# A change to a kernel

A Trainium2 kernel in raw Bass for eight cores. Each change is traced through the code before it is run; then its result is given, and at the end why.

## The inputs

From the reference program:

~~~python
D_MODEL = 1024
BATCH = 2
SEQ = 8192
DEPTH = 1
MIX_WIDTH = D_MODEL
HEAD_DIM = 64
ATTN_WIDTH = MIX_WIDTH // 2
CONV_DIM = MIX_WIDTH - ATTN_WIDTH
N_Q_HEADS = ATTN_WIDTH // HEAD_DIM
N_KV_HEADS = 2
GQA_GROUP = N_Q_HEADS // N_KV_HEADS
KV_WIDTH = N_KV_HEADS * HEAD_DIM
N_CONV_GROUPS = CONV_DIM // HEAD_DIM
WINDOW = 128
BLOCK = 128
CONV_WIDTH = 3
NUM_BUCKETS = 32
MAX_DISTANCE = 128
D_FF = 2816
EPS = 1e-6
IN_SPLITS = (ATTN_WIDTH, ATTN_WIDTH + KV_WIDTH, ATTN_WIDTH + 2 * KV_WIDTH,
             ATTN_WIDTH + 2 * KV_WIDTH + CONV_DIM,
             ATTN_WIDTH + 2 * KV_WIDTH + 2 * CONV_DIM)
IN_COLS = ATTN_WIDTH + 2 * KV_WIDTH + 3 * CONV_DIM
kernel_name = "hymba_swa_sink_shortconv_macaron_t5bias"
def setup_inputs(seed: int = 0) -> dict:
    key = jax.random.key(seed)
    ks = jax.random.split(key, 20)
    f32 = jnp.float32
    def nrm(k, shape, scale):
        return jax.random.normal(k, shape, f32) * scale
    def gain(k, shape):
        return 1.0 + 0.02 * jax.random.normal(k, shape, f32)
    L = DEPTH
    return {
        "x": nrm(ks[0], (BATCH, SEQ, D_MODEL), 1.0),
        "rel_bias_table": nrm(ks[1], (NUM_BUCKETS, N_Q_HEADS), 0.5),
        "ffn1_norm": gain(ks[2], (L, D_MODEL)),
        "ffn1_w_gate": nrm(ks[3], (L, D_MODEL, D_FF), D_MODEL ** -0.5),
        "ffn1_w_up": nrm(ks[4], (L, D_MODEL, D_FF), D_MODEL ** -0.5),
        "ffn1_w_down": nrm(ks[5], (L, D_FF, D_MODEL), D_FF ** -0.5),
        "mix_norm": gain(ks[6], (L, D_MODEL)),
        "w_in": nrm(ks[7], (L, D_MODEL, IN_COLS), D_MODEL ** -0.5),
        "conv_w": nrm(ks[8], (L, CONV_WIDTH, CONV_DIM), CONV_WIDTH ** -0.5),
        "attn_sinks": nrm(ks[9], (L, N_Q_HEADS), 0.5),
        "attn_out_norm": gain(ks[10], (L, ATTN_WIDTH)),
        "conv_out_norm": gain(ks[11], (L, CONV_DIM)),
        "w_out": nrm(ks[12], (L, MIX_WIDTH, D_MODEL), MIX_WIDTH ** -0.5),
        "ffn2_norm": gain(ks[13], (L, D_MODEL)),
        "ffn2_w_gate": nrm(ks[14], (L, D_MODEL, D_FF), D_MODEL ** -0.5),
        "ffn2_w_up": nrm(ks[15], (L, D_MODEL, D_FF), D_MODEL ** -0.5),
        "ffn2_w_down": nrm(ks[16], (L, D_FF, D_MODEL), D_FF ** -0.5),
        "final_norm": gain(ks[17], (D_MODEL,)),
    }
~~~

## The kernel

This version passes the check below. Parts that the changes do not touch are left out, as marked.

~~~python
import math
import numpy as np
import concourse.bass as bass
import concourse.mybir as mybir
from concourse.bass_utils import run_bass_kernel_spmd
from contextlib import ExitStack
F32 = mybir.dt.float32
BF16 = mybir.dt.bfloat16
AF = mybir.ActivationFunctionType
ALU = mybir.AluOpType
D = 1024
SEQ = 8192
# ... lines 13 to 15 left out
NSLOT = 6
NPAIR = 11
NJ = (4, 4, 3)
J0 = (0, 4, 8)
EPS = 1e-6
NSQ = 6
G_FFN1, G_MIX, G_FFN2, G_FINAL, G_CONVN, G_CONVW = 0, 8, 16, 24, 32, 36
NGCOL = 48
# ... lines 24 to 43 left out
HALO_BANK = (5, 0, 5, 2)
CONV_STEPS = tuple(enumerate(((0, 1), (1, 0), (1, 1), (2, 0), (2, 1), (3, 0), (3, 1)), 3))
SPLIT_C = ((0, 3), (1, 4), (2, 5))
SPLIT_B = ((0, 3), (1, 4), (0, 3))
SPLIT_F = ((6, 7), (2, 5), (6, 7))
PLAIN_BANK = {(0, 0): ((0, 3), (1, 4)), (0, 1): ((2, 5), (0, 6)), (1, 0): ((1, 4), (3, 6)), (1, 1): ((0, 5), (2, 1))}
# ... lines 50 to 52 left out
def down_entry(st, f, dp, jg):
    return PER_HALF * st + (NFFN + NMIX) * (f - 1) + 2 * NPAIR + 3 * dp + jg
def mix_entry(st, i):
    return PER_HALF * st + NFFN + i
def down_bank(dp, P):
    if (dp, P) == (0, 3):
        return 4
    return 3 * (dp % 2) + {1: 0, 2: 0, 6: 1, 7: 1, 4: 1, 5: 2, 3: 2}[P]
def down_rows(st, f):
    return [("m" if f == 1 else "f", st, t, o) for o, t in (ROWS_LAST if (st, f) == (1, 2) else ROWS)]
def row_twos(st, f):
    rows = down_rows(st, f)
    return [(rows[a], rows[b]) for a, b in (TWOS_LAST if (st, f) == (1, 2) else TWOS)]
def summed_rows(st, f):
    rows, twos = down_rows(st, f), row_twos(st, f)
# ... lines 68 to 74 left out
    for st in range(2):
# ... lines 76 to 106 left out
    def did(self, eng, *name):
        self.count[eng] += 1
        if self.known:
            assert self.value[(eng,) + name] == self.count[eng], name
        else:
            assert (eng,) + name not in self.value, name
            self.value[(eng,) + name] = self.count[eng]
        return self.sems[eng], 1
    def also(self, eng, *name):
        self.value[(eng,) + name] = self.count[eng]
    def at(self, eng, *name):
        if not self.known:
            return self.sems[eng], 1
        return self.sems[eng], self.value[(eng,) + name]
class Counting:
    def then_inc(self, sem, n):
        return self
    def wait_ge(self, sem, n):
        return self
# ... lines 126 to 133 left out
    def wait_ge(self, sem, n):
        if self.met.get(id(sem), 0) < n:
            self.met[id(sem)] = n
            self.eng.wait_ge(sem, n)
class Mem:
    def __init__(self, nc):
        self.nc = nc
        self.at = 16512
# ... lines 142 to 148 left out
    def overlay(self, es, *makers):
# ... lines 150 to 155 left out
        es.enter_context(self.nc.sbuf_tensor("ov%d" % at0, [128, (top - at0) // 4], F32))
        self.at = top
def build_program():
# ... lines 159 to 163 left out
    gains_d = nc.dram_tensor("gains", [128, NGCOL], F32, kind="ExternalInput").ap()
# ... lines 165 to 171 left out
    with ExitStack() as es:
        M = Mem(nc)
        gains = M.take(es, "gains_sb", [128, NGCOL], F32)
# ... lines 175 to 177 left out
        ones = M.take(es, "ones_sb", [128, 128], BF16)
# ... lines 179 to 186 left out
        W = [M.take(es, "w%d_sb" % i, [128, 7, 512], BF16) for i in range(NSLOT)]
# ... lines 188 to 220 left out
        X, MIX, CONV, EB, MK = [None] * 2, [None] * 2, [None] * 2, [None] * 2, [None] * 2
# ... lines 222 to 243 left out
        hq, ht, T, qT, kT = ns["hq"], ns["ht"], ns["T"], ns["qT"], ns["kT"]
        A, ah, p1b, u2, u3, sl, sq = ns["a"], ns["ah"], ns["p1"], ns["u2"], ns["u3"], ns["sl"], ns["sq"]
# ... lines 246 to 248 left out
        psall = es.enter_context(nc.psum_tensor("psall", [128, 8, 512], F32))
        ps = [psall[:, i, :] for i in range(8)]
        marks = Marks({name: es.enter_context(nc.semaphore(name)) for name in
                       ("tensor_result", "scalar_result", "vector_result", "gpsimd_result")})
        did, at = marks.did, marks.at
        PE, ACT, DVE, POOL = "tensor_result", "scalar_result", "vector_result", "gpsimd_result"
# ... lines 255 to 259 left out
        gains_landed, gattn_landed, sinks_landed, halo_landed, ident_landed, xh_landed = [
            es.enter_context(nc.semaphore(n + "_landed")) for n in ("gains", "gattn", "sinks", "halo", "ident", "xh")]
        def landed(n):
            return w_landed[n % NSLOT], 16 * (n // NSLOT + 1)
# ... lines 264 to 268 left out
        def h_row(kc, t, c0=0, c1=512):
# ... lines 270 to 314 left out
        NAMES = [mixer_ring(st) for st in range(2)]
# ... lines 316 to 325 left out
        def out_free(st, t, o):
# ... lines 327 to 331 left out
            last = [n for n in NAMES[st] if ring_bank(st, *n) == r][-1]
            return mix_taken(st, last)
        def rs_of(what, st, t):
            if t == "h":
                return rs[2]
            return rs[{"1": (0, 1), "m": (0, 1), "c": (2, 0), "2": (1, 2), "f": (2, 3) if st == 0 else (0, 1)}[what][t]]
        SQ = squared_rows()
        SQ_AT = {name: i for i, name in enumerate(SQ)}
        SECOND = {b: a for st in range(2) for f in (1, 2) for a, b in row_twos(st, f)}
# ... lines 341 to 344 left out
        def sl_free(st, f, *name):
# ... lines 346 to 348 left out
            old = silus(st, f)[i - 2]
# ... lines 350 to 352 left out
        def released(n):
# ... lines 354 to 367 left out
            dp, jg = divmod(i - 2 * NPAIR, 3)
            return PE, "down", st, f, dp, 4, jg
        def tensor(pe):
            pw = Waits(pe)
            def ones_row(name):
                what, st, t, o = name
                rows = [n for n in (summed_rows(st, 1 if what == "m" else 2) if what in "mf" else SQ) if n[:3] == name[:3]]
# ... lines 375 to 389 left out
            def first_norm(t, part=range(8)):
# ... lines 391 to 393 left out
                for i in part:
                    kc = FIRST_ROWS[0 if t == 0 else 1][i]
                    pw.wait_ge(*at(ACT, "sqx", t, kc))
                    inst = pe.matmul(ps[7][:, 0:n], lhsT=ones[:], rhs=h_row(kc, t), start=(i == 0), stop=(i == 7))
# ... lines 398 to 401 left out
            def product(st, f, j, c, P, bank, start):
# ... lines 403 to 413 left out
                for k in range(4):
                    if P <= 3:
                        pw.wait_ge(*at(DVE, "h", st, str(f), 1 if P == 3 else 0, k if P == 1 else 4 + k))
                    inst = pe.matmul(ps[bank], lhsT=w[:, wi, k * 128:(k + 1) * 128], rhs=hb[:, q, k, :],
                                     start=(start and k == 0), stop=(k == 3), skip_group_check=not start)
                inst.then_inc(*did(PE, "gu", st, f, j, c, P))
            def plain_row(j, t, fh, c, i):
# ... lines 421 to 423 left out
                inst = pe.matmul(ps[PLAIN_BANK[(j, t)][fh][c]], lhsT=W[n % NSLOT][:, 2 * fh + kc // 4, kc % 4 * 128:(kc % 4 + 1) * 128],
# ... lines 425 to 454 left out
            def halo_gu(j):
                pw.wait_ge(*(at(DVE, "ah", j - 1 if j > 2 else 0) if j > 1 else at(ACT, "rs", 0, "1", "h")))
                for c in range(2):
                    n = gu_entry(0, 1, j, c)
                    pw.wait_ge(*landed(n))
                    for fh in range(2):
                        c0 = (c * 2 + fh) * 128
                        for kc in range(8):
                            pw.wait_ge(*at(DVE, "h", 0, "1", "h", kc))
                            inst = pe.matmul(ps[halo_bank(j)][:, c0:c0 + 128],
# ... lines 465 to 480 left out
            def lead_split(st, f):
                def one(j, c):
                    bank = SPLIT_C[j][c]
                    if f == 2:
                        pw.wait_ge(*at(DVE, "xout", st, 1, {0: 4, 1: 5, 2: 6, 3: 7, 4: 2, 5: 3}[bank]))
                    else:
                        pw.wait_ge(*at(DVE, "xadd", 0, 2, *{0: (2, 2), 1: (2, 4), 2: (2, 3), 3: (3, 2), 4: (3, 4), 5: (3, 3)}[bank]))
                    product(st, f, j, c, 1, bank, True)
                def two(j, c):
# ... lines 490 to 561 left out
            def down_halo(dp):
                if dp == 0:
                    pw.wait_ge(*at(DVE, "add2", 0, 1, NPAIR - 1, 1))
                else:
                    pw.wait_ge(*at(DVE, "xadd", 0, 1, *((0, 2), (1, 3), (2, 3))[dp - 1]))
                pw.wait_ge(*at(DVE, "ah", NPAIR - 1))
                for half in range(2):
                    for jg in range(3):
                        n = down_entry(0, 1, dp, jg)
                        pw.wait_ge(*landed(n))
                        for k in range(NJ[jg]):
                            for fh in range(2):
                                j = J0[jg] + k
                                inst = pe.matmul(ps[HALO_BANK[dp]][:, half * 128:(half + 1) * 128],
                                                 lhsT=W[n % NSLOT][:, 2 * half + fh, k * 128:(k + 1) * 128], rhs=ah[:, 2 * j + fh, :],
                                                 start=(j == 0 and fh == 0), stop=(j == NPAIR - 1 and fh == 1))
                inst.then_inc(*did(PE, "down_halo", dp))
            def halo_norm():
                pw.wait_ge(*at(DVE, "xadd", 0, 1, 2, 2))
                for kc in range(8):
# ... lines 582 to 587 stand in the diff
                pre = [("1", 1, t, o) for t in range(2) for o in range(8)]
                top = NPAIR - 1
                for i, (dp, P) in enumerate(DOWN_LAST if last else DOWN):
                    bank = down_bank(dp, P)
                    if P == 1:
                        pw.wait_ge(*(at(ACT, "s0", st, f, top), at(DVE, "mul", st, f, top, 0), at(DVE, "xadd", st, f, 0, 2),
# ... lines 594 to 602 left out
                            pw.wait_ge(*at(DVE, "xhalo", dp - 1))
                    elif P == 3:
                        pw.wait_ge(*(at(DVE, "xadd", st, f, dp, 5) if dp else at(DVE, "mul", st, f, top, 2)))
                    elif P == 7:
                        pw.wait_ge(*at(DVE, "xadd", st, f, dp, 6))
                    else:
# ... lines 609 to 614 stand in the diff
                            pw.wait_ge(*landed(n))
                        else:
                            pw.wait_ge(*at(DVE, "w", n, wi))
                        if P <= 3:
                            pw.wait_ge(*at(DVE, "mul", st, f, J0[jg] + NJ[jg] - 1, {1: 1, 2: 3, 3: 2}[P]))
                        else:
                            pw.wait_ge(*at(DVE, "T", st, f, P, jg))
                        for k in range(NJ[jg]):
                            j = J0[jg] + k
                            rhs = A[:, j, {1: 1, 2: 3, 3: 2, 7: 0}[P], :] if P in (1, 2, 3, 7) else T[:, {6: 0, 5: 1, 4: 2}[P], j, :]
                            inst = pe.matmul(ps[bank], lhsT=W[n % NSLOT][:, wi, k * 128:(k + 1) * 128], rhs=rhs,
                                             start=(start and j == 0), stop=(j == NPAIR - 1), skip_group_check=not start)
                        if P == 4 or jg == 2:
                            inst.then_inc(*did(PE, "down", st, f, dp, P, jg))
# ... lines 629 to 632 left out
                    if (st, f) == (0, 2):
                        for _ in range(PRESTAT.get(i, 0)):
                            ones_row(pre.pop(0))
                    if f == 1 and i == len(DOWN) - 1:
                        continue
# ... lines 638 to 645 stand in the diff
                    pw.wait_ge(*landed(n))
                    pw.wait_ge(*at(DVE, "h", st, "m", t, kc))
                    inst = pe.matmul(ps[bank], lhsT=chunk(n, c, kc), rhs=h_row(kc, t), start=(kc == 0), stop=(kc == 7))
                    if kc == 7:
                        inst.then_inc(*did(PE, "proj", st, *stop_name))
# ... lines 651 to 654 left out
                def values(t, bank):
                    nb = 1 if t == "h" else 4
                    pw.wait_ge(*landed(m[0]))
                    for j in range(nb):
                        for kc in range(8):
                            pw.wait_ge(*at(DVE, "h", st, "m", t, kc))
                            inst = pe.matmul(ps[bank][:, j * 128:(j + 1) * 128], lhsT=h_row(kc, t, j * 128, (j + 1) * 128),
                                             rhs=chunk(m[0], 1, kc), start=(kc == 0), stop=(kc == 7))
                    inst.then_inc(*did(PE, "proj", st, "v", t))
# ... lines 664 to 681 left out
                def halo_kv():
                    pw.wait_ge(*at(DVE, "xadd", 0, 1, 3, 4))
                    for kc in range(8):
                        pw.wait_ge(*at(DVE, "h", 0, "m", "h", kc))
                        inst = pe.matmul(ps[4][:, 0:128], lhsT=chunk(m[0], 0, kc), rhs=hh[:, kc, :], start=(kc == 0), stop=(kc == 7))
                    inst.then_inc(*did(PE, "proj", 0, "k", "h"))
                    pw.wait_ge(*at(ACT, "rs", 0, "m", 1))
                    values("h", 7)
                def scores(lb, jc):
# ... lines 691 to 706 left out
                    for kv in range(2):
                        inst = pe.matmul(ps[6 * jc + kv].rearrange("p (c q) -> p c q", c=4),
                                         lhsT=kT[kv * 64:(kv + 1) * 64, block * 128:(block + 1) * 128],
                                         rhs=qT[kv * 64:(kv + 1) * 64, 0:4, lb * 128:(lb + 1) * 128], start=True, stop=True)
                    inst.then_inc(*did(PE, "scores", st, lb, jc))
                def weighted(lb):
# ... lines 713 to 717 left out
                    for kv in range(2):
                        for c in range(4):
                            for jc in range(2):
                                inst = pe.matmul(ps[6 + kv][:, c * 65:(c + 1) * 65],
                                                 lhsT=pT[:, lb % 2, jc * 2 + kv, c * 128:(c + 1) * 128],
                                                 rhs=vaug[:, lb + jc, kv, 0:65], start=(jc == 0), stop=(jc == 1))
                    inst.then_inc(*did(PE, "weighted", st, lb))
                def turned(lb):
                    bank = ring_bank(st, "mx", lb)
# ... lines 727 to 729 left out
                    for c in range(4):
                        inst = pe.matmul(ps[bank][:, c * 128:(c + 1) * 128], lhsT=anb[:, lb % 2, c * 128:(c + 1) * 128],
                                         rhs=identb[:], start=True, stop=True)
                    inst.then_inc(*did(PE, "turned", st, lb))
                def conv_halo(i):
                    bank = ring_bank(st, "hx", i)
                    pw.wait_ge(*at(*ring_free(st, "hx", i)))
                    pw.wait_ge(*landed(m[2 + i]))
                    for c in range(2):
                        for kc in range(8):
                            pw.wait_ge(*at(DVE, "h", 0, "m", "h", kc))
                            inst = pe.matmul(ps[bank][:, c * 256:c * 256 + 2], lhsT=chunk(m[2 + i], c, kc), rhs=hh[:, kc, 126:128],
                                             start=(kc == 0), stop=(kc == 7))
                    inst.then_inc(*did(PE, "proj", 0, "hx", i))
                def conv_taps(i, t):
                    bank = ring_bank(st, "y", i, t)
                    pw.wait_ge(*at(ACT, "tap", st, i, t))
                    pw.wait_ge(*at(DVE, "diag", i))
                    for r in (1, 2):
                        inst = pe.matmul(ps[bank], lhsT=diag[:, i * 2 + r - 1, :], rhs=cuT[:, i, t * 512 + r:t * 512 + r + 512],
                                         start=False, stop=(r == 2), skip_group_check=True)
                    inst.then_inc(*did(PE, "taps", st, i, t))
                def conv_stat(t):
# ... lines 753 to 755 left out
                    for i in range(4):
                        inst = pe.matmul(ps[6 + t], lhsT=ones[:], rhs=hq[:, t, i, :], start=(i == 0), stop=(i == 3))
                    inst.then_inc(*did(PE, "stat", st, "c", t))
                def out_half(t, o, half):
                    n, c = m[6 + o // 3], o % 3
                    bank = out_bank(t, o)
                    pw.wait_ge(*landed(n))
# ... lines 763 to 771 stand in the diff
                        inst.then_inc(*did(PE, "out", st, t, o))
                first_tile()
                if st == 0:
                    halo_kv()
                if st == 0:
                    conv_halo(0)
# ... lines 778 to 826 left out
            def ffn(st, f):
# ... lines 828 to 831 left out
                for j in range(2 if (st, f) == (0, 1) else 0, NPAIR):
# ... lines 833 to 841 left out
        def scalar(act):
# ... lines 843 to 845 left out
            def first_squares(t):
                for kc in FIRST_ROWS[0 if t == 0 else 1]:
# ... lines 848 to 851 left out
                    src = xh[:, kc, :] if t == "h" else X[0][:, t, kc, :]
                    act.activation(out=h_row(kc, t), in_=src, func=AF.Square).then_inc(*did(ACT, "sqx", t, kc))
            def square(name):
                what, st, t, o = name
                i = SQ_AT[name]
                if i >= NSQ:
                    old = SQ[i - NSQ]
                    aw.wait_ge(*(at(DVE, "two", *SECOND[old]) if old in SECOND else at(PE, "ones", *old)))
                if what == "2":
                    aw.wait_ge(*at(DVE, "xout", st, t, o))
                elif what == "1":
                    aw.wait_ge(x_landed[8 + t], 64)
# ... lines 864 to 869 stand in the diff
                               bias=epst[:, 0:1]).then_inc(*did(ACT, "ln", st, what, t))
                aw.wait_ge(*at(ACT, "ln", st, what, t))
                act.activation(out=rs_of(what, st, t)[:, 0:n], in_=ps[bank][:, 0:n], func=AF.Exp,
                               scale=-0.5).then_inc(*did(ACT, "rs", st, what, t))
            def last_row(what, st, t):
                return [n for n in (summed_rows(st, 1 if what == "m" else 2) if what in "mf" else SQ) if n[:3] == (what, st, t)][-1]
            def row_roots(what, st, t):
                roots(st, what, t, 6 + t, 512, 1.0 / D, "ones", *last_row(what, st, t))
            def gate(st, f, name, bank, summed):
# ... lines 879 to 882 left out
                return act.activation(out=sl_of(st, f, *name)[:], in_=ps[bank], func=AF.Silu)
# ... lines 884 to 952 left out
            def put_down(st, f, dp):
                aw.wait_ge(*at(PE, "down", st, f, dp, 1, 2))
                aw.wait_ge(*(at(ACT, "s1", st, f, NPAIR - 1), at(DVE, "xadd", st, f, 0, 3), at(DVE, "xadd", st, f, 0, 4),
# ... lines 956 to 958 left out
            def halo_squares():
                aw.wait_ge(*at(DVE, "xhalo", 3))
                for kc in range(8):
                    act.activation(out=hh[:, kc, :], in_=xh[:, kc, :], func=AF.Square).then_inc(*did(ACT, "sqm", kc))
            def down(st, f):
                rows = down_rows(st, f)
                what = "m" if f == 1 else "f"
# ... lines 966 to 979 left out
                for name in rows[:7]:
                    square(name)
                put_down(st, f, 2)
                for name in rows[7:10]:
                    square(name)
                if (st, f) == (1, 2):
                    put_down(st, f, 3)
# ... lines 987 to 994 stand in the diff
                put_down(st, f, 3)
                square(rows[11])
                if (st, f) == (0, 1):
                    halo_squares()
                square(rows[12])
                if (st, f) == (0, 1):
                    roots(0, "m", "h", 0, 128, 1.0 / D, "stat", "m", "h")
                square(rows[13])
                row_roots(what, st, 0)
                for name in rows[14:]:
                    square(name)
                if f == 1:
                    row_roots(what, st, 1)
            def mixer(st):
                def keys(t, bank):
                    n, c0 = (128, 0) if t == "h" else (512, 128 + t * 512)
                    aw.wait_ge(*at(PE, "proj", st, "k", t))
                    copy(kT[:, c0:c0 + n], ps[bank][:, 0:n]).then_inc(*did(ACT, "k", st, t))
                def queries(c, t, bank):
                    aw.wait_ge(*at(PE, "proj", st, "q", c, t))
                    copy(qT[:, c, t * 512:(t + 1) * 512], ps[bank]).then_inc(*did(ACT, "q", st, c, t))
# ... lines 1016 to 1036 left out
                def first_tap(i, t):
# ... lines 1038 to 1041 left out
                    act.activation(out=ps[ring_bank(st, "y", i, t)], in_=cuT[:, i, t * 512:t * 512 + 512], func=AF.Copy,
                                   scale=gains[:, G_CONVW + i:G_CONVW + i + 1]).then_inc(*did(ACT, "tap", st, i, t))
# ... lines 1044 to 1059 left out
                def conv_squares(t):
                    aw.wait_ge(*at(DVE, "conv", st, 3, t))
                    aw.wait_ge(*at(PE, "proj", st, "cb", 3, t))
                    act.activation(out=hq[:, t], in_=CONV[st][:, :, t * 512:(t + 1) * 512],
                                   func=AF.Square).then_inc(*did(ACT, "csq", st, t))
# ... lines 1065 to 1151 left out
        def vector(dve):
# ... lines 1153 to 1212 left out
            def rooted(j, t, fh):
                vw.wait_ge(*at(PE, "plain", j, t, fh, 0))
                vw.wait_ge(*at(ACT, "rs", 0, "1", t))
                dve.tensor_tensor(out=root_buffer(j, t, fh)[:], in0=ps[PLAIN_BANK[(j, t)][fh][0]], in1=rs_of("1", 0, t)[:],
                                  op=ALU.mult).then_inc(*did(DVE, "rooted", j, t, fh))
            def raw_product(j, t, fh):
                bank = PLAIN_BANK[(j, t)][fh][1]
                vw.wait_ge(*at(PE, "plain", j, t, fh, 1))
                vw.wait_ge(*at(ACT, "rs", 0, "1", t))
                dve.tensor_tensor(out=ps[bank], in0=ps[bank], in1=rs_of("1", 0, t)[:], op=ALU.mult).then_inc(*did(DVE, "up", j, t, fh))
                vw.wait_ge(*at(ACT, "gate", j, t, fh))
                vw.wait_ge(*at(DVE, "up", j, t, fh))
                dve.tensor_tensor(out=A[:, j, 2 * fh + t, :], in0=ps[bank], in1=root_buffer(j, t, fh)[:],
                                  op=ALU.mult).then_inc(*did(DVE, "plain", j, t, fh))
            def plain(t, fh):
                vw.wait_ge(*at(PE, "plain", 1, t, fh, 1))
                vw.wait_ge(*at(ACT, "gate", 1, t, fh))
                dve.tensor_tensor(out=A[:, 1, 2 * fh + t, :], in0=ps[PLAIN_BANK[(1, t)][fh][1]], in1=sl_of(0, 1, "p", 1, t, fh)[:],
                                  op=ALU.mult).then_inc(*did(DVE, "plain", 1, t, fh))
            def halo_up(j):
                vw.wait_ge(*at(ACT, "hsl", j))
                dve.tensor_tensor(out=ah[:, 2 * j:2 * j + 2, :].rearrange("p a b -> p (a b)"), in0=ps[halo_bank(j)][:, 256:512],
                                  in1=hsl[:], op=ALU.mult).then_inc(*did(DVE, "ah", j))
            def mul_first(st, f, j):
                vw.wait_ge(*at(PE, "gu", st, f, j, 1, 2))
                vw.wait_ge(*at(ACT, "gate1", st, f, j))
                dve.tensor_tensor(out=A[:, j, 0, :], in0=ps[SPLIT_C[j][1]], in1=sl_of(st, f, "o", j)[:],
                                  op=ALU.mult).then_inc(*did(DVE, "mul", st, f, j, 0))
            def pair(st, f, j):
                split = is_split(st, f, j)
                _, b, k = pair_banks(j, split)
                def add(u, c, P, name):
                    vw.wait_ge(*at(PE, "gu", st, f, j, c, P))
                    vw.wait_ge(*at(ACT, "u3" if u is u3 else "u2", st, f, j, c))
                    dve.tensor_tensor(out=u[c][:], in0=ps[k[c]], in1=u[c][:], op=ALU.add).then_inc(*did(DVE, name, st, f, j, c))
                late = (st, f, j) == (0, 1, 2)
                def product(q, in0, in1):
                    dve.tensor_tensor(out=A[:, j, q, :], in0=in0, in1=in1, op=ALU.mult).then_inc(*did(DVE, "mul", st, f, j, q))
# ... lines 1251 to 1281 left out
            def t_sum(st, f, P, jg):
                lo, hi = J0[jg], J0[jg] + NJ[jg]
                if P == 5:
                    vw.wait_ge(*at(PE, "gu", st, f, NPAIR - 1, 1, 3))
                    vw.wait_ge(*at(DVE, "mul", st, f, hi - 1, 1))
                    r = sub(T[:, 1, lo:hi, :], A[:, lo:hi, 0, :], A[:, lo:hi, 1, :])
                elif P == 6:
                    vw.wait_ge(*at(DVE, "T", st, f, 5, jg))
                    r = sub(T[:, 0, lo:hi, :], A[:, lo:hi, 2, :], T[:, 1, lo:hi, :])
                elif P == 4:
                    vw.wait_ge(*at(DVE, "T", st, f, 6, jg))
                    r = sub(T[:, 2, lo:hi, :], A[:, lo:hi, 3, :], T[:, 0, lo:hi, :])
                else:
                    vw.wait_ge(*at(DVE, "T", st, f, 5, jg))
                    r = sub(A[:, lo:hi, 0, :], A[:, lo:hi, 2, :], A[:, lo:hi, 0, :])
                r.then_inc(*did(DVE, "T", st, f, P, jg))
            def t_sums(st, f, P):
                for jg in range(3):
                    t_sum(st, f, P, jg)
            def xadd(st, f, dp, P):
                what = "m" if f == 1 else "f"
                rows = {2: ((dp, 1),), 3: ((dp, 0),), 6: ((dp, 0),), 7: ((4 + dp, 0),), 4: ((4 + dp, 1),),
                        5: ((4 + dp, 0), (dp, 0)) if dp == 0 else ((4 + dp, 0),)}[P]
                final = P in (2, 4) or (P == 5 if dp == 0 else P in (3, 7))
# ... lines 1306 to 1309 left out
                for o, t in rows:
                    name = ("row", st, what, t, o) if final else ("part", st, f, t, o, P)
                    dve.scalar_tensor_tensor(out=X[st][:, t, o, :], in0=ps[down_bank(dp, P)], scalar=0.5, in1=X[st][:, t, o, :],
                                             op0=ALU.mult, op1=ALU.add).then_inc(*did(DVE, *name))
                marks.also(DVE, "xadd", st, f, dp, P)
            def two(st, f, k):
                a, b = row_twos(st, f)[k]
                vw.wait_ge(*at(ACT, "sq", *a))
# ... lines 1318 to 1323 stand in the diff
                                         scalar=0.5, in1=xh[:, dp:dp + 5:4, :], op0=ALU.mult, op1=ALU.add).then_inc(*did(DVE, "xhalo", dp))
            def down(st, f):
                halo_too = (st, f) == (0, 1)
                def x(dp, *which):
                    for P in which:
                        xadd(st, f, dp, P)
# ... lines 1330 to 1344 left out
                two(st, f, 0)
# ... lines 1346 to 1353 left out
                two(st, f, 1)
                x(1, 7, 2)
                two(st, f, 2)
                x(1, 4)
                down_sums(st, f, 2, (4, 5))
                two(st, f, 3)
# ... lines 1360 to 1366 left out
                if (st, f) == (1, 2):
                    down_sums(st, f, 3)
                    two(st, f, 4)
                    x(3, 5, 6, 3, 7)
                    x(2, 2, 4)
                    final(1, 0, range(1))
# ... lines 1373 to 1379 stand in the diff
                x(2, 2)
                down_sums(st, f, 3, (4, 5, 6) if halo_too else (4, 5, 6, 2))
                two(st, f, 4)
                x(2, 4)
                if halo_too:
                    xhalo(3)
                    late_down_sums(3)
                x(3, 5)
                two(st, f, 5)
# ... lines 1389 to 1411 left out
            def final(st, t, rows):
                for kc in rows:
                    vw.wait_ge(*at(ACT, "rs", st, "f", t))
                    dve.scalar_tensor_tensor(out=X[st][:, t, kc, :], in0=X[st][:, t, kc, :],
                                             scalar=gains[:, G_FINAL + kc:G_FINAL + kc + 1], in1=rs_of("f", st, t)[:],
                                             op0=ALU.mult, op1=ALU.mult).then_inc(*did(DVE, "final", st, t, kc))
            def mixer(st):
                def biased(lb, jc):
# ... lines 1420 to 1422 left out
                    dve.tensor_tensor(out=s, in0=s, in1=B[:, jc, :].rearrange("p (a b) -> p a b", a=2),
                                      op=ALU.add).then_inc(*did(DVE, "biased", st, lb, jc))
                def values(t, bank):
# ... lines 1426 to 1428 left out
                    dve.tensor_copy(out=vaug[:, b0:b0 + nb, :, 0:64],
                                    in_=ps[bank][:, 0:nb * 128].rearrange("p (b k d) -> p b k d", b=nb, k=2, d=64)
                                    ).then_inc(*did(DVE, "v", st, t))
                def conv_gated(i, t):
                    vw.wait_ge(*at(PE, "proj", st, "cc", i, t))
                    vw.wait_ge(*at(ACT, "us", st, i, t))
                    dve.tensor_tensor(out=cuT[:, i, 2 + t * 512:514 + t * 512], in0=ps[ring_bank(st, "cc", i, t)], in1=uS[:, t, :],
                                      op=ALU.mult).then_inc(*did(DVE, "cu", st, i, t))
                def conv_gated_halo(i):
                    vw.wait_ge(*at(ACT, "ush", i))
                    dve.tensor_tensor(out=cuT[:, i, 0:2], in0=ps[ring_bank(0, "hx", i)][:, 256:258], in1=uS[:, 1, 0:2],
                                      op=ALU.mult).then_inc(*did(DVE, "cuh", i))
                def conv_out(i, t):
                    vw.wait_ge(*at(PE, "taps", st, i, t))
                    vw.wait_ge(*at(ACT, "bs", st, i, t))
                    dve.tensor_tensor(out=CONV[st][:, i, t * 512:(t + 1) * 512], in0=ps[ring_bank(st, "y", i, t)], in1=bS[:, t, :],
                                      op=ALU.mult).then_inc(*did(DVE, "conv", st, i, t))
                def att_out(lb):
# ... lines 1447 to 1449 left out
                    for kv in range(2):
                        den = ps[6 + kv][:, 0:260].rearrange("p (c e) -> p c e", e=65)[:, :, 64:65]
                        r = dve.tensor_tensor(out=rd[:, kv * 4:(kv + 1) * 4, 0:1], in0=den, in1=esink[:, kv * 4:(kv + 1) * 4, 0:1],
                                              op=ALU.add)
# ... lines 1454 to 1457 left out
                    for kv in range(2):
                        r = dve.tensor_tensor(out=atmp[:, lb % 2, kv * 256:(kv + 1) * 256].rearrange("p (c d) -> p c d", d=64),
                                              in0=ps[6 + kv][:, 0:260].rearrange("p (c e) -> p c e", e=65)[:, :, 0:64],
                                              in1=rd[:, kv * 4:(kv + 1) * 4, 0:1].broadcast_to([128, 4, 64]), op=ALU.mult)
                    r.then_inc(*did(DVE, "normz", st, lb))
                def att_normed(lb):
                    vw.wait_ge(*at(ACT, "aroot", st, lb))
                    vw.wait_ge(gattn_landed, 16)
                    if lb >= 2:
                        vw.wait_ge(*at(PE, "turned", st, lb - 2))
                    dve.scalar_tensor_tensor(out=anb[:, lb % 2, :], in0=atmp[:, lb % 2, :], scalar=sm[lb % 2][:, 2:3], in1=gattn[:],
                                             op0=ALU.mult, op1=ALU.mult).then_inc(*did(DVE, "anb", st, lb))
# ... lines 1470 to 1480 stand in the diff
                                      op=ALU.add).then_inc(*did(DVE, "xout", st, t, o))
                for kc in range(1, 8):
                    normed(st, "m", 0, kc)
                for jc in range(2):
                    for s in bias_landed:
                        vw.wait_ge(s, 16 * (st + 1))
                    dve.scalar_tensor_tensor(out=B[:, jc, :], in0=EB[st][:, jc, :], scalar=8.0, in1=MK[st][:, jc, :],
                                             op0=ALU.mult, op1=ALU.add).then_inc(*did(DVE, "bias", st, jc))
# ... lines 1489 to 1539 left out
            def lead_split(st, f):
                what = str(f)
# ... lines 1542 to 1596 left out
            def diagonals(i):
                vw.wait_ge(ident_landed, 16)
                for r in (1, 2):
                    col = G_CONVW + r * 4 + i
                    d = dve.tensor_scalar(out=diag[:, i * 2 + r - 1, :], in0=identf[:], scalar1=gains[:, col:col + 1], scalar2=None,
                                          op0=ALU.mult)
                d.then_inc(*did(DVE, "diag", i))
            def ffn(st, f):
                halo_too = (st, f) == (0, 1)
                early = (4, 5, 6) if halo_too else (4, 5, 6, 2)
                if halo_too:
                    lead_plain()
                else:
                    lead_split(st, f)
                for j in range(2 if halo_too else 0, NPAIR):
# ... lines 1612 to 1620 stand in the diff
                        pair_sums(st, f, 1, (4, 5))
                    elif j + 1 < NPAIR:
                        pair_sums(st, f, j + 1, early)
                    else:
                        down_sums(st, f, 0, early)
                    if halo_too:
# ... lines 1627 to 1638 left out
        def gpsimd(pool):
            gw = Waits(pool)
            def weights(n):
                w = W[n % NSLOT]
                if n >= NSLOT:
                    gw.wait_ge(*at(*released(n - NSLOT)))
                st, i = divmod(n, PER_HALF)
# ... lines 1646 to 1649 left out
                else:
                    k = i if i < NFFN else i - NMIX
                    c = NJ[(k % NFFN - 2 * NPAIR) % 3] * 128 if k % NFFN >= 2 * NPAIR else 512
# ... lines 1653 to 1656 left out
                pool.dma_start(out=out, in_=src).then_inc(w_landed[n % NSLOT], 16)
            def halved(n):
                w = W[n % NSLOT]
# ... lines 1660 to 1662 left out
                pool.dma_start(out=flat[:, 0:1024], in_=wf_d[k][:, 0:1024]).then_inc(w_landed[n % NSLOT], 16)
            def halved_rest(n):
                gw.wait_ge(*at(*released(n - NSLOT)))
                pool.dma_start(out=W[n % NSLOT][:, 2:4, :].rearrange("p a b -> p (a b)"),
                               in_=wf_d[n - PER_HALF][:, 1024:2048]).then_inc(rest(n)[0], 16)
            pool.memset(ones[:], 1.0).then_inc(*did(POOL, "ones"))
# ... lines 1669 to 1705 left out
        def sync(sp):
# ... lines 1707 to 1709 left out
            def stores(st, ts):
                for t in ts:
                    for i in range(4):
                        sw.wait_ge(*at(DVE, "final", st, t, 2 * i + 1))
# ... lines 1714 to 1770 left out
def kernel(x, rel_bias_table, ffn1_norm, ffn1_w_gate, ffn1_w_up, ffn1_w_down, mix_norm, w_in, conv_w, attn_sinks,
# ... lines 1772 to 1787 left out
        for dp in range(4):
# ... lines 1789 to 1814 left out
    gains = np.zeros((128, NGCOL), f32)
    def cols(v, n):
# ... lines 1817 to 1841 left out
    def rows(a):
# ... lines 1843 to 1862 left out
~~~

## The check

Each version is built for the chip and then run in the instruction-level simulator with its race detector on. The run must end, and the outputs must be finite and agree with the reference within bounds. A version can fail by a data race, a semaphore race, a deadlock, NaN or inf, wrong values, a read of memory that it has not written, or a refusal by the build. The simulator fills memory that was never written with NaN and refuses most reads of bytes that still belong to an earlier tile. The race detector takes semaphore waits and drains, with what follows from them, as order. Queue order serves between TensorE's matmuls and transposes, except in the row-tile case below; on another engine it does not order a compute instruction's write after an earlier compute instruction's read, whatever the distance. It also counts as data races, when nothing orders them, two engines on one PSUM bank and 32-partition quadrant, reads included; two matmuls from different row tiles of one tiling mode into one bank and quadrant; and two Pool instructions in which different Q7 cores both read or both write the same 16 partitions, the cores being counted from each operand's start partition. A wait on an engine's compute instruction covers its earlier compute instructions. Most reads of SBUF or PSUM bytes last written under another tensor's name are refused, padding included.

## Change 1, to the kernel above

~~~diff
--- before.py
+++ after.py
@@ -582,6 +582,25 @@
                     pw.wait_ge(*at(ACT, "sqm", kc))
                     inst = pe.matmul(ps[0][:, 0:128], lhsT=ones[:], rhs=hh[:, kc, :], start=(kc == 0), stop=(kc == 7))
                 inst.then_inc(*did(PE, "stat", "m", "h"))
+            def last_product(bank, wi):
+                for h in range(2):
+                    cols = slice(256 * h, 256 * h + 256)
+                    for jg in range(3):
+                        n = down_entry(1, 2, 3, jg)
+                        pw.wait_ge(*landed(n))
+                        pw.wait_ge(*at(DVE, "T", 1, 2, 4, jg))
+                        for k in range(NJ[jg]):
+                            j = J0[jg] + k
+                            inst = pe.matmul(ps[bank][:, cols], lhsT=W[n % NSLOT][:, wi, k * 128:(k + 1) * 128], rhs=T[:, 2, j, cols],
+                                             start=False, stop=(j == NPAIR - 1), skip_group_check=True)
+                    inst.then_inc(*did(PE, "last", h))
+            def last_ones(name):
+                for h in range(2):
+                    cols = slice(256 * h, 256 * h + 256)
+                    pw.wait_ge(*at(ACT, "last_square", h))
+                    inst = pe.matmul(ps[7][:, cols], lhsT=ones[:], rhs=sq[SQ_AT[name] % NSQ][:, cols], start=False, stop=True,
+                                     skip_group_check=True)
+                inst.then_inc(*did(PE, "ones", *name))
             def down(st, f):
                 last = (st, f) == (1, 2)
                 rows = summed_rows(st, f)
@@ -609,6 +628,9 @@
                         pw.wait_ge(*at(DVE, "xadd", st, f, dp, 7))
                     start = P in (1, 5) or (dp, P) == (0, 3)
                     wi = WBLOCK[P]
+                    if last and (dp, P) == (3, 4):
+                        last_product(bank, wi)
+                        continue
                     for jg in range(3):
                         n = down_entry(st, f, dp, jg)
                         if P in (1, 2, 4):
@@ -638,8 +660,9 @@
                     for _ in range((STAT_LAST if last else STAT).get(i, 0)):
                         ones_row(rows.pop(0))
                 if last:
-                    while rows:
+                    while len(rows) > 1:
                         ones_row(rows.pop(0))
+                    last_ones(rows[0])
             def mixer(st):
                 m = [mix_entry(st, i) for i in range(NMIX)]
                 def row_of(n, c, kc, t, bank, stop_name):
@@ -763,9 +786,9 @@
                     if half == 0:
                         pw.wait_ge(*at(*out_free(st, t, o)))
                         pw.wait_ge(*at(ACT, "mix", st, 4 * t + 3))
-                    else:
-                        pw.wait_ge(*at(DVE, "cmul", st, t))
                     for kc in range(4 * half, 4 * half + 4):
+                        if half == 1:
+                            pw.wait_ge(*at(DVE, "cmul", st, t, kc - 4))
                         inst = pe.matmul(ps[bank], lhsT=chunk(n, c, kc), rhs=MIX[st][:, kc, t * 512:(t + 1) * 512],
                                          start=(kc == 0), stop=(kc == 7))
                     if half == 1:
@@ -864,6 +887,15 @@
                 else:
                     aw.wait_ge(*at(DVE, "row", st, what, t, o))
                 act.activation(out=sq[i % NSQ][:], in_=X[st][:, t, o, :], func=AF.Square).then_inc(*did(ACT, "sq", *name))
+            def last_square(name):
+                what, st, t, o = name
+                i = SQ_AT[name]
+                old = SQ[i - NSQ]
+                aw.wait_ge(*(at(DVE, "two", *SECOND[old]) if old in SECOND else at(PE, "ones", *old)))
+                for h in range(2):
+                    cols = slice(256 * h, 256 * h + 256)
+                    aw.wait_ge(*at(DVE, "last_row", h))
+                    act.activation(out=sq[i % NSQ][:, cols], in_=X[st][:, t, o, cols], func=AF.Square).then_inc(*did(ACT, "last_square", h))
             def roots(st, what, t, bank, n, scale, *summed):
                 aw.wait_ge(*at(PE, *summed))
                 act.activation(out=ps[bank][:, 0:n], in_=ps[bank][:, 0:n], func=AF.Ln, scale=scale,
@@ -987,8 +1019,9 @@
                     for name in rows[10:12]:
                         square(name)
                     row_roots(what, st, 0)
-                    for name in rows[12:]:
+                    for name in rows[12:15]:
                         square(name)
+                    last_square(rows[15])
                     row_roots(what, st, 1)
                     return
                 square(rows[10])
@@ -1318,6 +1351,12 @@
                 vw.wait_ge(*at(ACT, "sq", *b))
                 sa, sb = sq[SQ_AT[a] % NSQ], sq[SQ_AT[b] % NSQ]
                 dve.tensor_tensor(out=sa[:], in0=sa[:], in1=sb[:], op=ALU.add).then_inc(*did(DVE, "two", *a))
+            def last_row():
+                for h in range(2):
+                    cols = slice(256 * h, 256 * h + 256)
+                    vw.wait_ge(*at(PE, "last", h))
+                    dve.scalar_tensor_tensor(out=X[1][:, 1, 7, cols], in0=ps[down_bank(3, 4)][:, cols], scalar=0.5,
+                                             in1=X[1][:, 1, 7, cols], op0=ALU.mult, op1=ALU.add).then_inc(*did(DVE, "last_row", h))
             def xhalo(dp):
                 vw.wait_ge(*at(PE, "down_halo", dp))
                 dve.scalar_tensor_tensor(out=xh[:, dp:dp + 5:4, :], in0=ps[HALO_BANK[dp]][:, 0:256].rearrange("p (a b) -> p a b", a=2),
@@ -1373,7 +1412,7 @@
                     two(st, f, 5)
                     x(3, 2)
                     final(1, 0, range(1, 4))
-                    x(3, 4)
+                    last_row()
                     final(1, 0, range(4, 8))
                     final(1, 1, range(8))
                     return
@@ -1470,11 +1509,10 @@
                 def conv_normed(t):
                     vw.wait_ge(*at(ACT, "rs", st, "c", t))
                     for i in range(4):
-                        r = dve.scalar_tensor_tensor(out=MIX[st][:, 4 + i, t * 512:(t + 1) * 512],
-                                                     in0=CONV[st][:, i, t * 512:(t + 1) * 512],
-                                                     scalar=gains[:, G_CONVN + i:G_CONVN + i + 1], in1=rs_of("c", st, t)[:],
-                                                     op0=ALU.mult, op1=ALU.mult)
-                    r.then_inc(*did(DVE, "cmul", st, t))
+                        dve.scalar_tensor_tensor(out=MIX[st][:, 4 + i, t * 512:(t + 1) * 512],
+                                                 in0=CONV[st][:, i, t * 512:(t + 1) * 512],
+                                                 scalar=gains[:, G_CONVN + i:G_CONVN + i + 1], in1=rs_of("c", st, t)[:],
+                                                 op0=ALU.mult, op1=ALU.mult).then_inc(*did(DVE, "cmul", st, t, i))
                 def out_add(t, o):
                     vw.wait_ge(*at(PE, "out", st, t, o))
                     dve.tensor_tensor(out=X[st][:, t, o, :], in0=ps[out_bank(t, o)], in1=X[st][:, t, o, :],
@@ -1612,9 +1650,9 @@
                     if (st, f, j) == (0, 1, 2):
                         pair(st, f, j)
                         continue
-                    if (st, f) == (1, 1) and j >= 3:
-                        t, kc = divmod(2 * (j - 3), 8)
-                        final(0, t, range(kc, kc + 2))
+                    if (st, f) == (1, 1) and 3 <= j < 9:
+                        for r in range(3 * (j - 3), min(3 * (j - 2), 16)):
+                            final(0, r // 8, (r % 8,))
                     if halo_too:
                         late_pair_sums(j)
                     if j == 0:
~~~

### Trace

1. The hunks, in order.
   - PE `last_product`: the final (dp 3, P 4) product is split into column halves 0:256 and 256:512 of one PSUM bank, with mark "last", h.
   - PE `last_ones`: the last ones-row is split likewise into `ps[7]`, waiting on ACT "last_square", h.
   - PE `down`: (3, 4) of the last down goes to `last_product` and continues; the tail loop leaves one row for `last_ones`.
   - PE `out_half`: the one "cmul", st, t wait becomes one per kc.
   - ACT `last_square`: halves of one `sq` slot; `down` calls it for `rows[15]`.
   - DVE `last_row`: halves of X[1][:, 1, 7], reading `ps[down_bank(3, 4)]`; it replaces `x(3, 4)`.
   - DVE `conv_normed`: a mark per i.
   - DVE `ffn`: `final(0, ...)` moves to three rows per j, for j 3 to 8.

2. `last_product`, the bank. `down_bank(3, 4)` skips the (0, 3) case and gives 3 * (3 % 2) + 1 = 4. So both halves use bank 4, and `ps[4]` is 512 fp32 per partition, exactly one 2 KiB bank. Half 0 is columns 0 to 255, half 1 columns 256 to 511, all on 128 partitions. Operands are W (128 by 128) and `T[:, 2, j, cols]`, 256 columns. That is legal for a matmul.

3. `last_product`, the waits on a hand run. For h = 0: jg 0 waits `landed(n)` and DVE "T", 1, 2, 4, 0, and runs j 0 to 3; jg 1 runs j 4 to 7; jg 2 runs j 8 to 10, with stop at j = 10. Then `inst.then_inc(*did(PE, "last", h))` raises the PE count. For h = 1 the waits are the same six values: the weights and the "T" sums, all met already by h = 0. The 11 matmuls on columns 256 to 511 therefore follow at once. No wait in the h = 1 trip names anything that DVE does after "last", 0.

4. `last_row` against this. DVE runs, for h = 0, `vw.wait_ge(*at(PE, "last", h))` and then `dve.scalar_tensor_tensor(out=X[1][:, 1, 7, cols], in0=ps[down_bank(3, 4)][:, cols], ...)`, a read of bank 4, columns 0 to 255, all four quadrants. Does anything order this read with PE's half 1 writes into bank 4? DVE waits only for "last", 0, which precedes half 1. PE waits on nothing from "last_row", 0. In the other direction, DVE waits for "last", 1 only before its second instruction. So the first DVE read and PE's 11 writes of half 1 are unordered, both in bank 4, on the same quadrants.

   The columns are disjoint, but that does not help: the Trainium skill's PSUM page states that a PE write and a VectorE read in one bank and quadrant collide even at disjoint columns, and that the guard must go by bank and quadrant. The check counts that pair as a data race. Before the change, `x(3, 4)` came after the whole product by way of its mark on the full P 4 product, so the pair is new.

5. `last_ones` and `last_square`. ACT squares columns of X into `sq[i % NSQ]`, half by half, and PE reads half 0 after "last_square", 0. ACT writing half 1 touches SBUF columns 256 to 511 while PE reads 0 to 255, which are disjoint SBUF bytes. Bank 7 is written by PE alone here until ACT's `row_roots` waits for "ones" of `rows[15]`, put on the last matmul of both halves. The slot's former user is awaited once through `old`, before either half. This part closes, provided that `rows[15]` of `ROWS_LAST` is (o 7, t 1). That table is left out, but xadd's P 4 at dp 3 names row (7, 1), as `last_row` does.

6. Names that vanish. "down", 1, 2, 3, 4, jg is no longer marked. `released(n)` would use it only for weights n + NSLOT; entries (1, 2, 3, jg) are the last three of the last half, so by the printed numbering no weights six later exist. "xadd", 1, 2, 3, 4 and "row", "f", 1, 7 lose their markers; the printed reader (`square`, for `rows[15]`) has been replaced. `final` waits on "rs". Further readers in left-out lines are not judged.

7. Order inside `down` on PE. DVE's list ends `x(3, 2)`, then (3, 4), so (3, 4) is the last of `DOWN_LAST`, and the `continue` skips only a ones count for that i; the `while len(rows) > 1` loop empties what remains. Does a cycle appear? PE "last" feeds DVE "last_row", which feeds ACT "last_square", which feeds `last_ones`, then "rs", "f", 1 and `final(1, 1)`. `final(1, 0, range(4, 8))` after `last_row` needs "rs", "f", 0, which ACT issues before `rows[12:15]`. No cycle is found.

8. `cmul`. DVE marks i 0 to 3; PE with half 1 runs kc 4 to 7 and waits for "cmul", kc − 4 = 0 to 3, so each MIX row 4 + i is awaited before its matmul reads it. All four are on record before the half's mark. That closes.

9. `final(0, ...)` in ffn (1, 1). j = 3 gives rows 0 to 2, j = 5 gives 6 to 8 (t 0 rows 6, 7 and t 1 row 0), and j = 8 gives 15 alone through min(18, 16). All sixteen are issued once, in order, earlier than before, so each store's wait on "final", st, t, 2i + 1 still has its mark. Each call waits on "rs", 0, "f", t.

10. Forecast. One fault was found and it is certain on every schedule as far as semaphore order goes: DVE's read of bank 4, half 0, beside PE's writes of bank 4, half 1. The build has nothing to refuse in it, and the values could still come out right in order of simulation, so the race detector is the likely first report: a PSUM bank conflict.

Verdict before the run: it fails with a data race (chance of passing: 4 in 100).

### Result

The version failed with a data race.

~~~text
PsumBankConflict: PSUM bank conflict (core 0): DVE READ(psall) and the earlier PE WRITE(psall) both use PSUM bank 4, partitions 0-31, and nothing orders them: the earlier instruction is PE instruction #5838 and engine DVE is only synchronized with PE instructions through #5827.
Prior Instruction I-7000 :  PE Matmult out=[dt.float32@psall_set+2304:[[4096, 128], [1, 256]]] in=[dt.bfloat16@T_sb_set+16640:[[16896, 128], [1, 256]], dt.bfloat16@w3_sb_set+1792:[[3584, 128], [1, 128]]] start_tensor_calc=False stop_tensor_calc=True tile_size=(128, 128) tile_position=(0, 0)  update:S[tensor_result]++1
Current Instruction I-11607 : DVE TensorScalarPtr out=[dt.float32@x1_sb_set+7680:[[8192, 128], [1, 256]]] in=[dt.float32@psall_set+2048:[[4096, 128], [1, 256]], 0.5, dt.float32@x1_sb_set+7680:[[8192, 128], [1, 256]]] op0=AluOpType.mult reverse0=False op1=AluOpType.add reverse1=False apply_transpose=False is_tensor_scalar_addr=False is_scalar_tensor_tensor=True is_tensor_tensor_scan=False negate_second_output=False  update:S[vector_result]++1
~~~

## Trying a fix

Step 4 found it: PE #5838, writing bank 4 from offset 2304, ends half 1, while DVE's read from 2048 knows only #5827, half 0's end. The first read needs "last", 1; making PE wait for "last_row", 0 could meet left-out tail order.

~~~diff
--- before.py
+++ after.py
@@ -1355,5 +1355,5 @@
                 for h in range(2):
                     cols = slice(256 * h, 256 * h + 256)
-                    vw.wait_ge(*at(PE, "last", h))
+                    vw.wait_ge(*at(PE, "last", 1))
                     dve.scalar_tensor_tensor(out=X[1][:, 1, 7, cols], in0=ps[down_bank(3, 4)][:, cols], scalar=0.5,
                                              in1=X[1][:, 1, 7, cols], op0=ALU.mult, op1=ALU.add).then_inc(*did(DVE, "last_row", h))
~~~

Both DVE reads now follow all 22 matmuls of `last_product`, so no PE write of bank 4 is left beside them. DVE, ACT and the last ones row still work by halves, on disjoint bytes. PE's product waits for nothing new, so no cycle arises, and no count changes. The remaining risk lies in the tail that the report hid: the left-out `ROWS_LAST` must end in row 7 of t 1, and the halves of `sq` and bank 7 must close. Chance of passing: 88 in 100.

The patched version stopped with an error in the simulator.

~~~text
RuntimeError: Attempt to read from psum tensor psall but that data is in the middle of an accumulation group. 
~~~

### A second try, on top of the first

The bank 4 conflict is no longer reported; another fault that it hid now shows. The message names only psall, no bank or instruction. Likely it is ACT's `row_roots` read of all 512 columns of bank 7: `ones_row`, whose matmul is left out, likely opens a checked group with its first row and closes it with its last. The change gave the closing row to `last_ones`, two matmuls of 256 columns with `skip_group_check=True`, which likely leave that group open. Bank 4 differs: its P 6, 7 and 4 products already skipped the check. A repair can close bank 7 at full width as before. `ones_row` does so, and needs a mark "sq" for row 7 of t 1; `last_square` can give it after its second half. Squares and row sums stay split.

~~~diff
--- before.py
+++ after.py
@@ -595,11 +595,4 @@
                                              start=False, stop=(j == NPAIR - 1), skip_group_check=True)
                     inst.then_inc(*did(PE, "last", h))
-            def last_ones(name):
-                for h in range(2):
-                    cols = slice(256 * h, 256 * h + 256)
-                    pw.wait_ge(*at(ACT, "last_square", h))
-                    inst = pe.matmul(ps[7][:, cols], lhsT=ones[:], rhs=sq[SQ_AT[name] % NSQ][:, cols], start=False, stop=True,
-                                     skip_group_check=True)
-                inst.then_inc(*did(PE, "ones", *name))
             def down(st, f):
                 last = (st, f) == (1, 2)
@@ -661,7 +654,6 @@
                         ones_row(rows.pop(0))
                 if last:
-                    while len(rows) > 1:
+                    while rows:
                         ones_row(rows.pop(0))
-                    last_ones(rows[0])
             def mixer(st):
                 m = [mix_entry(st, i) for i in range(NMIX)]
@@ -897,4 +889,5 @@
                     aw.wait_ge(*at(DVE, "last_row", h))
                     act.activation(out=sq[i % NSQ][:, cols], in_=X[st][:, t, o, cols], func=AF.Square).then_inc(*did(ACT, "last_square", h))
+                marks.also(ACT, "sq", *name)
             def roots(st, what, t, bank, n, scale, *summed):
                 aw.wait_ge(*at(PE, *summed))
~~~

The last ones row again takes the path that passed before the change: one matmul of full width, with its own group flags, after both halves of the square. `marks.also` records the count of "last_square", 1, so the wait covers both halves and no increment is added. PE's count falls by nothing that is marked. The risks are left-out lines of `ones_row`, and that the open group lies in bank 4 instead, whose two halves stay as they are. Chance of passing: 82 in 100.

The patched version passed the check.

The run bears out both patches together: the last product's bank and the ones row now close, though no chip ran it. The first was run alone and met the second fault; the second was not tried without the first. This cures the race but gives up the overlap of PE's second half with DVE's first addition, and the split ones row; "last", 0 is left unread. The second cause guessed at the left-out `ones_row`, and no run tells apart the skipped check and the half width.

## Why change 1 failed

The rule that decides the race stands in the check and on the skill's PSUM page: two engines on one bank and quadrant need an order, even at disjoint columns. Before the change `x(3, 4)` likely waited for the whole product; its wait is left out.

A chip would be harmed: that page measured `PSUM_COLLISION` for TensorE writes against VectorE reads at disjoint columns, with colliding reads mostly wrong. This kernel on a chip: not run.

The second fault falls under a rule of the simulator: a PSUM read is refused while the accumulation group of its data is open. Before the change an unsplit `ones_row` gave the last row; giving it back ended the refusal, so the fault lay in `last_ones`. Its halves had `stop=True`, so either their width or `skip_group_check=True` likely kept them from closing the group. On trn2 this part is another matter: the same page measured that the flag for the last matmul of a group has no observable effect. The second patch therefore meets a rule of the simulator; nothing shown says that a chip would need it.

The trace in hindsight. Steps 2 to 4 decided the race, and their cause was the right one.

Step 5 is false in "This part closes": it judged bytes and waits, and left out the accumulation group in bank 7. With one `ones_row` in place of the two halves the refusal was gone.

Step 7 is false in "skips only a ones count": `continue` also jumps the three-group matmul loop with its "down" marks, and left-out lines. Step 9 is false in "earlier than before" for all sixteen: rows 0 and 1 were at j = 3 and row 3 at j = 4 already; row 2 and rows 4 to 15 move earlier.

Step 4's account of the old `x(3, 4)` wait rests on left-out lines in `xadd`, step 5 on `ROWS_LAST`, step 7 on `DOWN_LAST`.

The patched version keeps the `cmul` marks, the moved `final` calls, `last_product` and the halves of `last_square`. Its pass shows that the order that steps 8 and 9 found holds in the simulator, that no reader there misses a mark that step 6 lists as gone, and that step 7's "No cycle is found" holds there.

To carry over. When one matmul group is split into column parts so that another engine can start on the first part, check whether the parts share a PSUM bank and quadrant. Disjoint columns do not separate a PE write from a VectorE read there; a semaphore order, another bank or another quadrant does. Check as well that the simulator counts the accumulation group as closed by the split parts before the bank is read.
